# A change to a kernel

A Trainium2 kernel in raw Bass. Each change is traced through the code before it is run; then its result is given, and at the end why.

## The inputs

From the reference program:

~~~python
D_MODEL = 1024
BATCH = 1
SEQ = 512
DEPTH = 2
DEC_BATCH = 8
DEC_SEQ = 8
PAST_LEN = 4096
PAGE_SIZE = 128
H_RET = 4
DK_RET = D_MODEL // 8
DV_RET = D_MODEL // 4
D_RET_QK = H_RET * DK_RET
D_RET_V = H_RET * DV_RET
RET_CHUNK = 128
ROPE_BASE = 10000.0
D_LRU = D_MODEL
N_LRU_BLOCKS = 8
LRU_BLOCK = D_LRU // N_LRU_BLOCKS
CONV_W = 4
RG_C = 8.0
D_FF = 4 * D_MODEL
NORM_EPS = 1e-6
GN_EPS = 1e-5
D_IN = 2 * D_RET_QK + 2 * D_RET_V + 2 * D_LRU + 2 * D_MODEL
kernel_name = 'hybrid_retention_rglru_adaln_step'
_drawn_inputs = setup_inputs
def setup_inputs(seed: int = 0) -> dict:
    key = jax.random.key(seed)
    ks = jax.random.split(key, 32)
    f32 = jnp.float32
    def nrm(k, shape, scale):
        return jax.random.normal(k, shape, f32) * scale
    u = jax.random.uniform(ks[20], (DEPTH, D_LRU), f32, 0.9, 0.999)
    a0 = u ** (1.0 / RG_C)
    lru_lambda = jnp.log(a0) - jnp.log1p(-a0)
    return {
        'x_prompt': nrm(ks[0], (BATCH, SEQ, D_MODEL), 1.0),
        'x_sample': nrm(ks[1], (DEC_BATCH, DEC_SEQ, D_MODEL), 1.0),
        'c_prompt': nrm(ks[2], (BATCH, D_MODEL), 1.0),
        'c_sample': nrm(ks[3], (DEC_BATCH, D_MODEL), 1.0),
        'state_ret': nrm(ks[4], (DEPTH, DEC_BATCH, H_RET, DK_RET, DV_RET), 0.5),
        'state_lru': nrm(ks[5], (DEPTH, DEC_BATCH, D_LRU), 0.5),
        'state_conv': nrm(ks[6], (DEPTH, DEC_BATCH, CONV_W - 1, D_LRU), 1.0),
        'w_ada': nrm(ks[7], (DEPTH, D_MODEL, 6 * D_MODEL), 0.5 * D_MODEL ** -0.5),
        'b_ada': nrm(ks[8], (DEPTH, 6 * D_MODEL), 0.01),
        'norm1_g': 1.0 + nrm(ks[9], (DEPTH, D_MODEL), 0.02),
        'norm2_g': 1.0 + nrm(ks[10], (DEPTH, D_MODEL), 0.02),
        'w_in': nrm(ks[11], (DEPTH, D_MODEL, D_IN), D_MODEL ** -0.5),
        'w_proj_ret': nrm(ks[12], (DEPTH, D_RET_V, D_MODEL), D_RET_V ** -0.5),
        'w_proj_lru': nrm(ks[13], (DEPTH, D_LRU, D_MODEL), D_LRU ** -0.5),
        'w_out': nrm(ks[14], (DEPTH, D_MODEL, D_MODEL), D_MODEL ** -0.5),
        'conv_w': nrm(ks[15], (DEPTH, CONV_W, D_LRU), CONV_W ** -0.5),
        'conv_b': nrm(ks[16], (DEPTH, D_LRU), 0.01),
        'w_rg_a': nrm(ks[17], (DEPTH, N_LRU_BLOCKS, LRU_BLOCK, LRU_BLOCK), LRU_BLOCK ** -0.5),
        'b_rg_a': nrm(ks[18], (DEPTH, D_LRU), 0.01),
        'w_rg_x': nrm(ks[19], (DEPTH, N_LRU_BLOCKS, LRU_BLOCK, LRU_BLOCK), LRU_BLOCK ** -0.5),
        'b_rg_x': nrm(ks[21], (DEPTH, D_LRU), 0.01),
        'lru_lambda': lru_lambda,
        'w_mlp1': nrm(ks[22], (DEPTH, D_MODEL, D_FF), D_MODEL ** -0.5),
        'w_mlp2': nrm(ks[23], (DEPTH, D_FF, D_MODEL), D_FF ** -0.5),
        'final_g': 1.0 + nrm(ks[24], (D_MODEL,), 0.02),
    }
def setup_inputs(seed=0):
    import zlib
    import numpy as np
    out = dict(_drawn_inputs(seed))
    spreads = {}
    factors = {'norm2_g': 4.523, 'b_rg_a': 38.392, 'b_rg_x': 8.0, 'final_g': 8.224}
    for name, (base, spread) in spreads.items():
        noise = np.random.default_rng([zlib.crc32(name.encode()), seed]).standard_normal(out[name].shape)
        drawn = base * np.exp(spread * noise) if base else spread * noise
        out[name] = __import__('jax').numpy.asarray(drawn.astype(out[name].dtype))
    for name, factor in factors.items():
        out[name] = (out[name] * factor).astype(out[name].dtype)
    return out
~~~

## The kernel

This version passes the check below. Parts that the changes do not touch are left out, as marked.

~~~python
from contextlib import ExitStack
import numpy as np
import concourse.bass as bass
from concourse import mybir
F32 = mybir.dt.float32
F32R = mybir.dt.float32r
ALU = mybir.AluOpType
ACT = mybir.ActivationFunctionType
DM, SEQ, DEPTH, DB, DS, PAST = 1024, 512, 2, 8, 8, 4096
HEADS, DK, DV, CHUNK = 4, 128, 256, 128
GELU_CUBE = 0.044715
NORM_EPS, GN_EPS, DEC_W = 1e-6, 1e-5, 4
KT = DM // 128
COLS = 32
HALVES = 64
HALF_P, HALF_S = SEQ // 2, DB * DS // 2
HALF = HALF_P + HALF_S
TOK = 2 * HALF
GROUPS = 1 + DB
# ... lines 20 to 27 left out
NB_S = DB * DS
# ... lines 29 to 31 left out
AT_Q, AT_K, AT_V = 0, 4, 8
AT_MA, AT_G, AT_XL, AT_GL, _, AT_MB, AT_LRU, AT_OUT = (16 + 8 * n for n in range(8))
AT_MLP = AT_OUT + 8
QUARTERS = 4
LAYER_TILES = AT_MLP + QUARTERS * 16
# ... lines 37 to 39 left out
for _name, _w in (("ident", 128), ("mean", 128), ("strips", 96), ("pick", 128), ("cos", TOK), ("sin", TOK), ("qdec", HEADS * (CHUNK + DS)), ("mask", HEADS * CHUNK),
                  ("mask_s", HEADS * NB_S), ("kdm", HEADS * DB // 2), ("kdec", HEADS), ("cdec", HEADS),
# ... lines 42 to 47 left out
class Chain:
    def __init__(self, eng, sem, base):
        self.eng, self.sem, self.base, self.n = eng, sem, base, 0
    def link(self, ins, carry=None):
        self.n += 1
        ins.then_inc(self.sem, 1)
        self.eng.wait_ge(self.sem, self.base + self.n)
        if carry is not None:
# ... lines 56 to 63 stand in the diff
    return tile[:, :, HALF_P:HALF]
def build(nc, stream, ada_in, x_in, c_in, small_in, fg_in, h0_in, conv_in, wrg_in, state_in, const_in,
          y_out, ret_p_out, lru_out, conv_out, ret_s_out):
    ctx = ExitStack()
    with ctx:
        at = [(nc.sbuf_base + 31) // 32 * 32]
        def place(name, shape, dt=F32, offset=None):
            size = int(np.prod(shape[1:])) * 4
            if offset is None:
                offset = at[0]
                at[0] += (size + 31) // 32 * 32
                assert at[0] <= nc.sbuf_usable_end, (name, at[0])
            t = nc.alloc_sbuf_tensor_at(name, shape, dt, offset=offset)
            offs[name] = offset
            return t
        offs = {}
        raw = place("raw", [128, 4, 1024])
        weight_h = place("weight_h", [128, 2, 1024], F32R)
        weight_l = place("weight_l", [128, 2, 1024], F32R)
        x = place("x", [128, KT, TOK])
        h_hi = place("h_hi", [128, KT, TOK], F32R)
        h_lo = place("h_lo", [128, KT, TOK], F32R)
# ... lines 86 to 89 left out
        o_t = place("o_t", [128, KT, TOK], F32, offs["b_hi"])
        tmp = place("tmp", [128, 8, TOK])
        side = place("side", [128, 2, 672])
        v_tok = place("v_tok", [128, SEQ // 128, DM], F32, offs["tmp"])
        v_s = place("v_s", [128, DM], F32, offs["side"])
        lo = offs["b_lo"]
        ada_raw = [place(f"ada_raw{n}", [128, 1024], F32, offs["mix"] + n * 4096) for n in range(4)]
        ada_row = place("ada_row", [128, 512], F32, offs["mix"] + 4 * 4096)
        two_raw = [place(f"two_raw{n}", [128, 1024], F32, at_byte) for n, at_byte in
                   enumerate([offs["qk"] + 2 * TOK * 4 + q * 4096 for q in range(3)] + [offs["side"]])]
        first_raw = [ada_raw] + [[place(f"first_raw{g}_{q}", [128, 1024], F32, offs[home] + q * 4096) for q in range(4)]
                                 for g, home in ((1, "b_hi"), (2, "b_lo"), (3, "h_lo"))]
        x_part = place("x_part", [128, 2, NB_S], F32, offs["side"] + 4096)
        on_p = place("on_p", [128, 2, DV], F32, offs["tmp"] + 4 * 4096)
        p_m = place("p_m", [128, 2, CHUNK], F32, lo + 8192)
        kd_p = place("kd_p", [128, 2, DK], F32, lo + 9216)
        k_st = place("k_st", [128, 2, 2, CHUNK], F32, lo + 10240)
# ... lines 107 to 112 stand in the diff
        o_lo = place("o_lo", [128, KT, TOK], F32R, offs["tmp"])
        lru_t = place("lru_t", [128, 8, TOK], F32, lo)
        s_p = place("s_p", [128, 2, DV], F32, offs["taps"])
        kd_s = place("kd_s", [128, DB // 2, DK], F32, offs["taps"])
# ... lines 117 to 123 left out
        ada = place("ada", [128, 6 * KT, GROUPS])
# ... lines 125 to 148 left out
        ident, mean_w, strips, pick = cst("ident"), cst("mean"), cst("strips"), cst("pick")
        acc = [ctx.enter_context(nc.psum_tensor(f"acc{n}", [128, 2, 512], F32)) for n in range(2)]
        misc = ctx.enter_context(nc.psum_tensor("misc", [128, 4, 512], F32))
        def sem(name):
            return ctx.enter_context(nc.semaphore(name))
        raw_loaded = [sem(f"raw_loaded{n}") for n in range(4)]
        h_split, l_split, tile_done, acc_free = sem("h_split"), sem("l_split"), sem("tile_done"), sem("acc_free")
# ... lines 156 to 161 left out
        first_loaded = [ada_loaded] + [[sem(f"first_loaded{g}_{n}") for n in range(4)] for g in range(1, ADA_PROLOGUE)]
        two_loaded = [sem(f"two_loaded{n}") for n in range(4)]
        ada_used, ada_copied = sem("ada_used"), sem("ada_copied")
# ... lines 165 to 171 stand in the diff
        on_ready, on_turned, o_t_ready, ret_p_stored = sem("on_ready"), sem("on_turned"), sem("o_t_ready"), sem("ret_p_stored")
        state_loaded, state_stored = [sem(f"state_loaded{n}") for n in range(2)], [sem(f"state_stored{n}") for n in range(2)]
        s_stage_ready, s_scores_ready, s_masked_ready = sem("s_stage_ready"), sem("s_scores_ready"), sem("s_masked_ready")
        s_o_ready, s_update_ready, s_state_ready = sem("s_o_ready"), sem("s_update_ready"), sem("s_state_ready")
        s_mv_ready, s_gstd_ready, s_chain, s_on_ready = sem("s_mv_ready"), sem("s_gstd_ready"), sem("s_chain"), sem("s_on_ready")
        s_turned, s_o_t_ready = sem("s_turned"), sem("s_o_t_ready")
# ... lines 178 to 181 left out
        gates_ready, gates_read, r_ready, a_ready, e_ready, e_root = sem("gates_ready"), sem("gates_read"), sem("r_ready"), sem("a_ready"), sem("e_ready"), sem("e_root")
# ... lines 183 to 189 left out
        scaled, s_scaled, spread, spread_kept = sem("scaled"), sem("s_scaled"), sem("spread"), sem("spread_kept")
        c_cleared, strip_ready, hist_ready = sem("c_cleared"), sem("strip_ready"), sem("hist_ready")
        def carry(eng):
# ... lines 193 to 199 stand in the diff
        std, rstd = qk[:, 0, 0:HALF], qk[:, 0, HALF:TOK]
# ... lines 201 to 206 stand in the diff
            return rows[:, :, 1:GROUPS].rearrange("p k (a b) -> p k a b", a=2).unsqueeze(4).to_broadcast([128, KT, 2, DB // 2, DS])
        def column(tile, m):
            return tile[:, m:m + 1, 0:1].rearrange("p o a -> p (o a)")
# ... lines 210 to 215 left out
        def _(sp):
            def load(t, slot):
                sp.dma_start(raw[:, slot, :], stream[bass.ds(t, 1)].rearrange("o p n -> (o p) n")).then_inc(raw_loaded[slot], 16)
            def load_range(lay, first, count):
                with sp.Fori(0, count // 4) as i:
                    for j in range(4):
                        sp.wait_ge(l_split, lay * LAYER_TILES + i * 4 + (first + j + 1))
                        load(lay * LAYER_TILES + i * 4 + (first + j + 4), j)
            def load_ada(n, before):
                for j in range(4):
                    sp.wait_ge(ada_used, before * 4 + j + 1)
                    sp.dma_start(ada_raw[j][:], ada_in[n * 4 + j]).then_inc(ada_loaded[j], 16)
            def load_first(n):
                for j in range(4):
                    sp.dma_start(first_raw[n][j][:], ada_in[(n + 2) % ADA_PROLOGUE * 4 + j]).then_inc(first_loaded[n][j], 16)
            def load_two(n):
                for j in range(4):
# ... lines 233 to 238 stand in the diff
            for t in (2, 3):
                load(t, t)
            sp.dma_start(const[:, NFIRST:NCONST], const_in[:, NFIRST:NCONST]).then_inc(tables_loaded, 16)
            for lay in range(DEPTH):
                if lay == 0:
                    for t in range(AT_MA):
                        load_step(lay, t)
                        if t % 2 == 1 and t < 13:
# ... lines 247 to 253 stand in the diff
                load_ada(n, n - 1 - lay)
                load_two(n + 1)
                load_range(lay, AT_OUT + 4, 4)
                if lay == 0:
                    for qt in range(QUARTERS):
                        for t in range(16):
                            sp.wait_ge(l_split, qt * 16 + (AT_MLP + t + 1))
# ... lines 261 to 268 left out
            for m in range(0, KT, 2):
                sp.wait_ge(y_done if m < 6 else y_rest, m + 1 if m < 6 else m - 5)
                sp.dma_start(y_out[:, m, :], tmp[:, m, :]).then_inc(stored, 16)
        @block.scalar
        def _(act):
# ... lines 274 to 276 left out
            act.dma_start(tmp[:, 0, 0:KT * GROUPS], c_in).then_inc(c_loaded, 16)
# ... lines 278 to 280 left out
            for t in range(2):
                act.dma_start(raw[:, t, :], stream[t]).then_inc(raw_loaded[t], 16)
# ... lines 283 to 290 left out
            A(e_neg, tmp[:, 3, 0:16], ACT.Exp, scale=-1.0).then_inc(setup_act, 1)
            for dst, src in [(fg[:], fg_in), (lru_c[:], h0_in), (conv_c[:], conv_in)]:
                act.dma_start(dst, src).then_inc(params_loaded, 16)
            for t in range(2):
                act.dma_start(wrg[:, t, :], wrg_in[t]).then_inc(wrg_loaded[t], 16)
            def split_h(lay, off, i, j):
                act.wait_ge(tile_done, lay * LAYER_TILES + i * 4 + (off + j + 1))
                act.wait_ge(raw_loaded[(j + 2) % 4], lay * (LAYER_TILES * 4) + i * 16 + 16 * (off // 4 + (j + 2) // 4 + 1))
                A(weight_h[:, j % 2, :], raw[:, (j + 2) % 4, :], ACT.Copy).then_inc(h_split, 1)
            def copied(lay, off, i, j):
                act.wait_ge(acc_free, lay * LAYER_TILES + i * 4 + (off + j + 3))
# ... lines 302 to 305 left out
            def ada_row_out(p):
                act.wait_ge(ada_used, p * 8 + 8)
                A(ada_row[:], misc[:, 2 + p % 2, :], ACT.Copy).then_inc(ada_copied, 1)
            def ada_sum_out(p):
# ... lines 310 to 312 left out
                A(ada_sum[:].rearrange("p (g q) c -> p g q c", g=2), pair[:, :, :, 0:GROUPS], ACT.Copy).then_inc(ada_out_ready, 1)
# ... lines 314 to 316 left out
            def norm_std(n):
                act.wait_ge(mean_ready, n + 1)
                A(std, misc[:, 0, 0:HALF], ACT.Sqrt, bias=eps_n[:]).then_inc(std_ready, 1)
            def scale_tile(m, scale):
                A(prompt(one(tmp, m)), prompt(one(x, m)), ACT.Identity, scale=column(scale, m)).then_inc(scaled, 1)
            def load_root_table():
                A(gstd[:, 0:1], eps_n[:], ACT.Sqrt)
            def high(n, shift_at):
                for m in range(KT):
                    act.wait_ge(xn_ready, n * 9 + (m + 2 if n and m else m + 1))
# ... lines 327 to 333 stand in the diff
                norm_std(n)
                ada_row_out(pair)
                ada_sum_out(pair)
                high(n, shift_at)
            for lay in range(DEPTH):
# ... lines 339 to 361 left out
                        elif t % 4 == 1:
                            ada_sum_out(p)
                for t in range(AT_V):
# ... lines 365 to 375 stand in the diff
                    A(dst, misc[:, 3, :].rearrange("p (c d) -> p c d", c=4), ACT.Copy).then_inc(o_t_ready, 1)
                def store_state(i):
                    act.wait_ge(s_ready, lay * 8 + (i * 4 + 4) + 1)
                    act.dma_start(ret_p_out[bass.ds(lay * 4 + i * 2, 2)].rearrange("h p n -> p h n"), s_p[:]).then_inc(ret_p_stored, 16)
                def load_state(i, e):
                    act.wait_ge(state_stored[e], lay * 32 + i * 16 + 1)
# ... lines 382 to 384 left out
                for t in range(8):
                    i, c = t // 4, t % 4
                    n = lay * 8 + t
                    if t == 4:
                        split_h(lay, AT_MA, zero, t)
# ... lines 390 to 394 left out
                    A(one(mix, zero + t), one(mix, zero + t), ACT.Sigmoid).then_inc(ma_ready, 1)
# ... lines 396 to 401 left out
                def round_gated(m):
                    act.wait_ge(g_gated, lay * 8 + m + 1)
                    A(one(b_hi, m), one(tmp, m), ACT.Copy).then_inc(g_rounded, 1)
                for i in range(2):
                    for j in range(4):
# ... lines 407 to 415 left out
                        A(one(tmp, zero + m), acc[j % 2][:, :, 0:HALF], ACT.Sigmoid).then_inc(g_sig, 1)
# ... lines 417 to 422 left out
                        else:
# ... lines 424 to 427 left out
                            last.then_inc(s_o_t_ready, 1)
                            act.wait_ge(s_state_ready, n * 4 + 4)
                            act.dma_start(ret_s_out[bass.ds(lay, 1), :, bass.ds(i * 2 + e, 1)].rearrange("l b h p n -> p (l b h) n"), s_s[:, e]).then_inc(state_stored[e], 16)
                for m in range(KT):
                    n, a, strip = lay * 8 + m, acc[m % 2][:, :, 0:HALF], side[:, m % 2, 0:STRIP]
                    act.wait_ge(tile_done, lay * LAYER_TILES + (AT_XL + m + 1))
                    act.wait_ge(conv_kept, lay * 8 + max(m - 1, 0) + 1)
                    act.wait_ge(acc_free, lay * LAYER_TILES + (AT_XL + m + 2))
                    A(halves(strip[:, PAD:PAD + SEQ]), prompt(a), ACT.Copy)
                    fresh = strip[:, PAD + SEQ:STRIP].rearrange("p (a b t) -> p a b t", a=2, t=PAD + DS)[:, :, :, PAD:PAD + DS]
                    A(fresh, sample(a).rearrange("p a (b t) -> p a b t", t=DS), ACT.Copy).then_inc(acc_free, 1)
                    split_h(lay, AT_XL, 0, m)
                    act.wait_ge(acc_free, lay * LAYER_TILES + (AT_XL + m + 3))
# ... lines 441 to 446 left out
                def gate_tanh(m):
# ... lines 448 to 452 left out
                    A(halves(t1), misc[:, 2:4, 0:HALF], ACT.Tanh, bias=half_bx[:, lm:lm + 1], scale=0.5).then_inc(gates_read, 1)
# ... lines 454 to 465 left out
                def gelu_square(m):
# ... lines 467 to 470 left out
                    act.wait_ge(acc_free, lay * LAYER_TILES + (AT_GL + 2 * m + 2))
                    A(halves(side[:, m % 2, 0:TOK]), a, ACT.Square)
                    A(halves(g), a, ACT.Copy).then_inc(acc_free, 1)
                def gelu_root(m):
                    act.wait_ge(cube_ready, lay * 8 + m + 1)
                    A(side[:, m % 2, 0:TOK], side[:, m % 2, 0:TOK], ACT.Tanh, scale=0.7978845608028654 * GELU_CUBE).then_inc(gelu_tanh, 1)
                for e in range(2):
                    act.wait_ge(state_stored[e], lay * 32 + 32 + 1)
# ... lines 479 to 488 left out
                with act.Fori(0, 2) as i:
                    for j in range(4):
# ... lines 491 to 493 left out
                        A(one(tmp, m), acc[j % 2][:, :, 0:HALF], ACT.Sigmoid).then_inc(mb_sig, 1)
                        A(one(b_hi, m), one(qk, m), ACT.Copy).then_inc(y_rounded, 1)
# ... lines 496 to 499 left out
                act.wait_ge(tile_done, lay * LAYER_TILES + (AT_LRU + 8))
                for m in range(KT):
                    act.wait_ge(m_ready, lay * 8 + m + 1)
                    A(one(b_hi, zero + m), one(mix, zero + m), ACT.Copy).then_inc(m_rounded, 1)
# ... lines 504 to 519 left out
                for qt in range(QUARTERS):
                    for m in range(8):
# ... lines 522 to 524 left out
                        A(one(b_hi, m), tmp[:, 2 + m % 2, :].rearrange("p (a b) -> p a b", a=2), ACT.Copy).then_inc(u_rounded, 1)
                    if qt == QUARTERS - 1 and lay == 0:
                        act.wait_ge(scales_ready, 2 * lay + 3)
                    for m in range(8):
                        split_h(lay, AT_MLP + 8, qt * 4, m)
                        ada_in_mlp(qt, 8 + m)
                        if qt == QUARTERS - 1 and m:
# ... lines 532 to 534 left out
                            else:
                                A(tmp[:, m - 1, :], x[:, m - 1, :], ACT.Identity, scale=fg[:, m - 1:m]).then_inc(scaled, 1)
# ... lines 537 to 540 left out
            A(tmp[:, KT - 1, :], x[:, KT - 1, :], ACT.Identity, scale=fg[:, KT - 1:KT]).then_inc(scaled, 1)
            norm_std(2 * DEPTH)
            act.wait_ge(spread, 2 * DEPTH + 1)
            A(qk[:, 1, :].rearrange("p (a b) -> p a b", a=2), misc[:, 0:2, 0:HALF], ACT.Copy).then_inc(spread_kept, 1)
# ... lines 545 to 548 left out
            for m in range(1, KT, 2):
                act.wait_ge(y_done if m < 6 else y_rest, m + 1 if m < 6 else m - 5)
                act.dma_start(y_out[:, m, :], tmp[:, m, :]).then_inc(stored, 16)
# ... lines 552 to 557 left out
        def _(dve):
            V = nc.vector
            dve.sem_inc(acc_free, 2)
# ... lines 561 to 593 left out
            def first_split(t):
                dve.wait_ge(raw_loaded[t], 16)
                V.tensor_copy(weight_h[:, t, :], raw[:, t, :]).then_inc(h_split, 1)
                dve.wait_ge(h_split, t + 1)
                V.tensor_tensor(weight_l[:, t, :], raw[:, t, :], weight_h[:, t, :].bitcast(F32), ALU.subtract).then_inc(l_split, 1)
            def split_l(lay, off, i, j):
                dve.wait_ge(h_split, lay * LAYER_TILES + i * 4 + (off + j + 3))
                V.tensor_tensor(weight_l[:, j % 2, :], raw[:, (j + 2) % 4, :], weight_h[:, j % 2, :].bitcast(F32), ALU.subtract).then_inc(l_split, 1)
            def done(lay, off, i, j):
                dve.wait_ge(tile_done, lay * LAYER_TILES + i * 4 + (off + j + 1))
            def copied(lay, off, i, j):
                dve.wait_ge(acc_free, lay * LAYER_TILES + i * 4 + (off + j + 3))
            def root(n):
                dve.wait_ge(std_ready, n + 1)
# ... lines 608 to 618 stand in the diff
                                           ALU.add, ALU.subtract).then_inc(h_ready, 1)
            def norm(n, scale, shift_at):
                scale_samples(n, x, scale)
                if n == 0:
# ... lines 623 to 626 left out
                V.tensor_tensor(samples(tmp), samples(tmp), spread_s.unsqueeze(1).to_broadcast([128, KT, 2, HALF_S]), ALU.mult).then_inc(s_scaled, 1)
                for m in range(KT):
                    dve.wait_ge(scaled, n * KT + m + 1)
                    V.tensor_tensor(prompt(one(tmp, m)), prompt(one(tmp, m)), spread_p, ALU.mult).then_inc(xn_ready, 1)
# ... lines 631 to 637 stand in the diff
                carry(dve)
                def gains(lay, scale, seg, g_at):
                    gb = small[:, bass.ds(lay, 1), g_at:g_at + KT].rearrange("p o k -> p (o k)").unsqueeze(2).to_broadcast([128, KT, GROUPS])
                    V.scalar_tensor_tensor(scale[:], ada[:, seg * KT:(seg + 1) * KT, :], 1.0, gb, ALU.add, ALU.mult).then_inc(scales_ready, 1)
# ... lines 642 to 651 left out
                for off, factor in ((AT_Q, 1.0), (AT_K, DK ** -0.5)):
                    for j in range(4):
                        split_l(lay, off, 0, j)
                        done(lay, off, 0, j)
                        a = acc[j % 2][:, :, 0:HALF]
                        c0 = 4 * (j % 2)
                        t1, t2 = (o_t[:, c0 + q, :].rearrange("p (a b) -> p a b", a=2) for q in range(2))
                        dve.wait_ge(qk_ready, lay * 8 + max(off - AT_Q + j - 1, 0) + 1)
                        V.scalar_tensor_tensor(t1, a, factor, cos, ALU.mult, ALU.mult)
                        V.scalar_tensor_tensor(t2[0:64], a[64:128], factor, sin[64:128], ALU.mult, ALU.mult)
# ... lines 662 to 674 stand in the diff
                        dve.wait_ge(scores_ready, n + 1)
                        for e in range(2):
                            h = i * 2 + e
                            V.tensor_tensor(p_m[:, e, :], misc[:, 0, e * 256:e * 256 + 128], mask[:, bass.ds(h, 1), :].rearrange("p o t -> p (o t)"), ALU.mult)
                            last = V.tensor_scalar(kd_p[:, e, :], misc[:, 0, e * 256 + 128:e * 256 + 256], kdec[:, bass.ds(h, 1)], None, ALU.mult)
                        last.then_inc(masked_ready, 1)
                        done(lay, AT_MA, i, c)
                        V.tensor_copy(one(mix, i * 4 + c), acc[c % 2][:, :, 0:HALF]).then_inc(acc_free, 1)
                        split_l(lay, AT_MA, i, c)
                        dve.wait_ge(o_ready, n + 1 + 1)
                        if c == 0:
                            dve.wait_ge(ret_p_stored, lay * 32 + i * 16 + 1)
# ... lines 687 to 700 left out
                def split_gated(m):
                    dve.wait_ge(g_rounded, lay * 8 + m + 1)
                    V.tensor_tensor(one(o_lo, m), one(tmp, m), one(b_hi, m).bitcast(F32), ALU.subtract).then_inc(o_split, 1)
                for i in range(2):
                    for j in range(4):
# ... lines 706 to 709 left out
                        if j % 2 == 0:
# ... lines 711 to 715 left out
                            dve.wait_ge(ret_p_stored, lay * 32 + 32 + 1)
                            km = kdm[:, bass.ds(h, 1), :].rearrange("p o b -> p (o b)").unsqueeze(2).to_broadcast([NB_S, DB // 2, DK])
                            V.tensor_tensor(kd_s[0:NB_S], kt, km, ALU.mult).then_inc(s_masked_ready, 1)
                        split_l(lay, AT_G, i, j)
                        dve.wait_ge(g_sig, lay * 8 + i * 4 + (j + 1))
                        V.tensor_tensor(one(tmp, m), acc[j % 2][:, :, 0:HALF], one(tmp, m), ALU.mult).then_inc(acc_free, 1)
# ... lines 722 to 727 left out
                        for half in range(2):
                            pair = 2 * half + j % 2
                            s = s_s[:, e, 2 * pair:2 * pair + 2, :].rearrange("p b n -> p (b n)")
                            V.scalar_tensor_tensor(s, s, cdec_s[:, bass.ds(h, 1)], misc[:, 2 + half, :], ALU.mult, ALU.add).then_inc(s_state_ready, 1)
# ... lines 732 to 734 left out
                        if j % 2 == 0:
                            dve.wait_ge(s_gstd_ready, n + 1)
                            ch.link(V.reciprocal(grs[:, 0:1], gstd[:, 0:1]))
                            V.tensor_scalar(on_s[:], o, mv[:, 0, 0:1], grs[:, 0:1], ALU.subtract, ALU.mult).then_inc(s_on_ready, 1)
                for m in range(KT):
# ... lines 740 to 760 left out
                    V.tensor_copy(kept, rows_s[:, :, DS:DS + PAD]).then_inc(conv_kept, 1)
                    if m < 2:
                        split_gated(6 + m)
                def gated_input(m):
                    n = lay * 8 + m
                    _, t0, t1, _, _ = lru_rows(m)
                    dve.wait_ge(gates_read, n + 1 + 1)
                    V.tensor_scalar(t0, t0, 0.5, 0.5, ALU.mult, ALU.add).then_inc(r_ready, 1)
                    V.scalar_tensor_tensor(halves(t1), halves(t1), 1.0, one(qk, m), ALU.add, ALU.mult)
                def root_argument(m):
# ... lines 771 to 774 left out
                    V.scalar_tensor_tensor(t0, t0, 1.0, t2, ALU.add, ALU.mult).then_inc(e_ready, 1)
                def scans(m):
# ... lines 777 to 783 left out
                    first = lambda b: sample(b).rearrange("p a (b t) -> p a b t", t=DS)[:, :, :, 0]
# ... lines 785 to 794 left out
                    V.tensor_copy(lru_c[:, n, 1:GROUPS].rearrange("p (a b) -> p a b", a=2),
                                  sample(h).rearrange("p a (b t) -> p a b t", t=DS)[:, :, :, DS - 1]).then_inc(scans_done, 1)
                def gelu_inner(m):
                    dve.wait_ge(acc_free, lay * LAYER_TILES + (AT_GL + 2 * m + 3))
                    V.scalar_tensor_tensor(side[:, m % 2, 0:TOK], side[:, m % 2, 0:TOK], 1.0 / GELU_CUBE, lru_rows(m)[0], ALU.add, ALU.mult).then_inc(cube_ready, 1)
                def gelu(m):
                    dve.wait_ge(gelu_tanh, lay * 8 + (m + 1))
                    g = lru_rows(m)[0]
                    V.scalar_tensor_tensor(g, side[:, m % 2, 0:TOK], 1.0, g, ALU.add, ALU.mult).then_inc(gelu_ready, 1)
                def gated_scan(m):
                    dve.wait_ge(scans_done, lay * 8 + m + 2)
                    dve.wait_ge(gelu_ready, lay * 8 + m + 2)
                    V.scalar_tensor_tensor(one(qk, m), halves(lru_rows(m)[0]), 0.5, one(qk, m), ALU.mult, ALU.mult).then_inc(y_ready, 1)
                zero = lay * 0
                gated_input(0)
                for m in range(KT):
# ... lines 811 to 815 left out
                    V.tensor_tensor(one(mix, m), acc[1][:, :, 0:HALF], one(mix, m), ALU.mult).then_inc(acc_free, 1)
# ... lines 817 to 822 left out
                with dve.Fori(0, 2) as i:
                    for j in range(4):
# ... lines 825 to 828 left out
                        V.tensor_tensor(one(b_lo, m), one(qk, m), one(b_hi, m).bitcast(F32), ALU.subtract).then_inc(acc_free, 1)
                def merge(i, j):
                    m = i * 4 + j
                    done(lay, AT_LRU, i, j)
                    V.tensor_tensor(one(tmp, m), acc[j % 2][:, :, 0:HALF], one(tmp, m), ALU.mult).then_inc(acc_free, 1)
# ... lines 834 to 896 left out
        def _(pool):
# ... lines 898 to 919 left out
            for lay in range(DEPTH):
# ... lines 921 to 928 left out
                for i in range(2):
                    for c in range(4):
# ... lines 931 to 933 left out
                        cols = slice((c // 2) * HALF + (c % 2) * CHUNK, (c // 2) * HALF + (c % 2) * CHUNK + CHUNK)
# ... lines 935 to 940 left out
                def stage_samples(h):
# ... lines 942 to 944 left out
                    dst = q_sm[:].rearrange("p (a b s) -> p a b s", a=2, s=COLS)[:, :, :, 0:DS]
                    src = sample(one(qk, h)).rearrange("p a (b t) -> p a b t", t=DS)
# ... lines 947 to 950 left out
                def gate_head(h):
                    pool.wait_ge(s_o_t_ready, lay * 4 + h + 1 + 1)
                    for m in (2 * h, 2 * h + 1):
                        pool.wait_ge(acc_free, lay * LAYER_TILES + (AT_G + m + 3))
                        G.tensor_tensor(one(tmp, m), one(tmp, m), one(o_t, m), ALU.mult).then_inc(g_gated, 1)
# ... lines 956 to 960 left out
                pool.wait_ge(acc_free, lay * LAYER_TILES + (AT_LRU + 2))
# ... lines 962 to 964 left out
                for qt in range(QUARTERS):
# ... lines 966 to 968 left out
                    for j in range(8):
                        pool.wait_ge(acc_free, lay * LAYER_TILES + qt * 16 + (AT_MLP + j + 3))
                        G.tensor_tensor(tmp[:, 2 + j % 2, :], tmp[:, j % 2, :], tmp[:, j % 2, :], ALU.mult).then_inc(u_ready, 1)
# ... lines 972 to 979 left out
            for m in range(6, KT):
                G.tensor_tensor(tmp[:, m, :], tmp[:, m, :], qk[:, 1, :], ALU.mult).then_inc(y_rest, 1)
        @block.tensor
        def _(pe):
            M = nc.tensor.matmul
            for one_more in start_at_1["pe"]:
                pe.sem_inc(one_more, 1)
            def stream_tile(lay, off, i, j, rhs_hi, rhs_lo, ready=None):
                pe.wait_ge(l_split, lay * LAYER_TILES + i * 4 + (off + j + 1))
                pe.wait_ge(acc_free, lay * LAYER_TILES + i * 4 + (off + j + 1))
                for k in range(KT):
                    if ready is not None:
                        ready(k)
                    wh = weight_h[:, j % 2, k * 128:(k + 1) * 128]
                    wl = weight_l[:, j % 2, k * 128:(k + 1) * 128]
                    for n, (w, r) in enumerate(((wh, rhs_hi), (wh, rhs_lo), (wl, rhs_hi))):
                        for half in range(2):
                            last = M(acc[j % 2][:, half, 0:HALF], w, r[:, k, half * HALF:(half + 1) * HALF], start=(k == 0 and n == 0), stop=(k == KT - 1 and n == 2))
                last.then_inc(tile_done, 1)
# ... lines 999 to 1004 left out
            def mean_square(n):
                pe.wait_ge(squares_ready, n + 1)
                for h in range(2):
                    rows, cols = strips_of(h)
                    M(misc[rows, 0, 0:HALF], mean_w[:, 0:HALVES], qk[:, 0, cols], start=True, stop=False)
                pe.wait_ge(act_squares, KT // 2 + n)
                for h in range(2):
                    rows, cols = strips_of(h)
# ... lines 1013 to 1020 left out
            def first_mean():
                pe.wait_ge(squares_ready, 1)
                pe.wait_ge(act_squares, KT // 2)
                for m in range(KT):
                    for h in range(2):
                        rows, cols = strips_of(h)
                        last = M(misc[rows, 0, 0:HALF], mean_w[:, 0:HALVES], qk[:, m, cols], start=(m == 0), stop=(m == KT - 1))
                last.then_inc(mean_ready, 1)
            def first_pair(lay, off, n):
                pe.wait_ge(l_split, lay * LAYER_TILES + off + 2)
                pe.wait_ge(acc_free, lay * LAYER_TILES + off + 2)
                for j in range(2):
                    for k in range(KT):
                        if j == 0:
                            pe.wait_ge(h_rounded, n * 9 + k + 2)
# ... lines 1036 to 1038 left out
                for j in range(2):
                    for k in range(KT):
                        if j == 0:
                            pe.wait_ge(h_ready, n * 9 + k + 2)
                        for half in range(2):
                            last = M(acc[j][:, half, 0:HALF], weight_h[:, j, k * 128:(k + 1) * 128], h_lo[:, k, half * HALF:(half + 1) * HALF], start=False, stop=(k == KT - 1))
                    last.then_inc(tile_done, 1)
            pe.wait_ge(setup_dve, 1)
            for lay in range(DEPTH):
                def ada_group(n, loads, slots=ada_raw, loaded=ada_loaded):
# ... lines 1049 to 1051 left out
                    for j in range(4):
                        pe.wait_ge(loaded[j], loads * 16 + 16)
                        for kk in range(2):
                            k = 2 * j + kk
                            cols = slice(COLS * (k % 4), COLS * (k % 4 + 1))
# ... lines 1057 to 1086 left out
                            ada_group(n, n + ADA_SHIFT)
                        elif t % 4 == 1:
                            turn(n // 2)
                first_pair(lay, AT_Q, 2 * lay)
# ... lines 1091 to 1111 stand in the diff
                    for e in range(2):
                        for half in range(2):
                            last = nc.tensor.transpose(misc[:, 3, (2 * e + half) * 128:(2 * e + half + 1) * 128], on_p[:, e, half * 128:(half + 1) * 128], ident)
                    last.then_inc(on_turned, 1)
                for i in range(2):
                    for c in range(4):
                        n = lay * 8 + (i * 4 + c)
                        pe.wait_ge(stage_ready, n + 1)
                        for e in range(2):
                            qc = qk[:, bass.ds(lay * 0 + (i * 2 + e), 1), (c // 2) * HALF + (c % 2) * CHUNK:(c // 2) * HALF + (c % 2) * CHUNK + CHUNK].rearrange("p o t -> p (o t)")
# ... lines 1122 to 1136 stand in the diff
                            M(misc[:, 1, e * 256:e * 256 + 256], p_m[:, e, :], v, start=True, stop=(c == 0))
                            if c:
                                M(misc[:, 1, e * 256:e * 256 + 256], q_st[:, c % 2, e, :], s_p[:, e, :], start=False, stop=True)
                            last = M(misc[:, 2, e * 256:e * 256 + 256], kd_p[:, e, :], v, start=True, stop=True)
                        last.then_inc(o_ready, 1)
                def sample_scores(n, h):
                    pe.wait_ge(s_stage_ready, n + 1)
                    M(misc[0:NB_S, 0, 0:NB_S], k_ss[:], sample(one(qk, h)), start=True, stop=True)
                    nc.tensor.transpose(misc[0:NB_S, 0, 128:256], k_ss[:], ident).then_inc(s_scores_ready, 1)
                def sample_o(n, v):
                    pe.wait_ge(s_masked_ready, n + 1)
                    pe.wait_ge(s_o_t_ready, n + 1)
                    carry(pe)
# ... lines 1150 to 1162 left out
                for i in range(2):
                    for j in range(4):
# ... lines 1165 to 1172 left out
                        if j % 2 == 0:
                            pe.wait_ge(state_loaded[e], lay * 32 + i * 16 + 16)
                            sample_o(n, v_s[0:NB_S, v_cols])
                            pe.wait_ge(o_t_ready, lay * 8 + 8 + 1)
# ... lines 1177 to 1188 left out
                def gates(m):
# ... lines 1190 to 1192 left out
                    pe.wait_ge(gates_read, n + 1)
# ... lines 1194 to 1198 left out
                pe.wait_ge(s_o_t_ready, lay * 4 + 4 + 1)
# ... lines 1200 to 1224 left out
def constants():
# ... lines 1226 to 1230 left out
    half = DK // 2
# ... lines 1232 to 1245 left out
    tok = np.arange(NB_S)
    diff = tok[None, :] - tok[:, None]
    same = (tok[None, :] // DS == tok[:, None] // DS) & (diff >= 0)
    put("mask_s", np.where(same[:, None], np.exp(np.maximum(diff, 0)[:, None] * log_g[None, :, None]), 0.0))
    own = tok[:, None] // DS % (DB // 2) == np.arange(DB // 2)[None, :]
    put("kdm", own[:, None, :] * np.exp((DS - 1.0 - tok % DS)[:, None, None] * log_g[None, :, None]))
    put("kdec", np.exp((CHUNK - 1.0 - idx)[:, None] * log_g[None]))
    put("cdec", np.broadcast_to(np.exp(CHUNK * log_g), (128, HEADS)))
    put("cdec_s", np.broadcast_to(np.exp(DS * log_g), (128, HEADS)))
    put("ident", np.eye(128))
    put("mean", np.full((128, 128), 1.0 / DM))
    put("pick", np.broadcast_to(np.arange(128)[:, None] % HALVES == 0, (128, 128)))
    put("strips", (np.arange(128)[:, None] % COLS == np.arange(96)[None, :]) & (np.arange(96)[None, :] % PAIR < GROUPS))
# ... lines 1259 to 1264 stand in the diff
    a = np.moveaxis(a, -1, 0)
    return np.ascontiguousarray(np.moveaxis(a.reshape((KT, 128) + a.shape[1:]), 0, 1))
def behind_prompt(a):
    return np.ascontiguousarray(np.concatenate([np.zeros_like(a[:, :, :1]), a], axis=2))
def kernel(**inputs):
    import concourse.bacc as bacc
    from concourse.bass_utils import run_bass_kernel_spmd as run
    a = {k: np.asarray(v) for k, v in inputs.items()}
    w = []
# ... lines 1274 to 1280 stand in the diff
            w += [w1[q * 8:(q + 1) * 8], tiles(w2[q * 1024:(q + 1) * 1024])]
    w.append(w[0][:STREAM - DEPTH * LAYER_TILES])
    w_ada = np.concatenate([ada_tiles(a["w_ada"][l]) for l in range(DEPTH)])
    stream = np.concatenate(w)
    xp = per_feature(a["x_prompt"][0]).reshape(128, KT, 2, HALF_P)
    xs = per_feature(a["x_sample"].reshape(NB_S, DM)).reshape(128, KT, 2, HALF_S)
    small = np.concatenate([
        a["b_ada"].reshape(DEPTH, 48, 128), a["norm1_g"].reshape(DEPTH, KT, 128), a["norm2_g"].reshape(DEPTH, KT, 128),
        a["conv_w"].reshape(DEPTH, DEC_W * KT, 128)] + [a[n].reshape(DEPTH, KT, 128) for n in ("conv_b", "b_rg_a", "b_rg_x", "lru_lambda")], axis=1)
    w_rg = np.concatenate([a["w_rg_a"], a["w_rg_x"]], axis=3).reshape(DEPTH * KT, 128, 256)
    arrays = {
        "stream": stream,
        "ada_in": w_ada,
        "x_in": np.ascontiguousarray(np.concatenate([xp, xs], axis=3).reshape(128, KT, TOK)),
# ... lines 1295 to 1319 left out
~~~

## The check

Each version is built for the chip and then run in the instruction-level simulator with its race detector on. The run must end, and the outputs must be finite and agree with the reference within bounds. A version can fail by a data race, a semaphore race, a deadlock, NaN or inf, wrong values, a read of memory that it has not written, or a refusal by the build. The simulator fills memory that was never written with NaN and refuses most reads of bytes that still belong to an earlier tile.

## Change 1, to the kernel above

~~~diff
--- before.py
+++ after.py
@@ -56,8 +56,6 @@
             carry(self.eng)
 def one(buf, m):
     return buf[:, bass.ds(m, 1), :].rearrange("p o (a b) -> p (o a) b", a=2)
-def v_bank(j):
-    return 2 if j >= 6 else 0
 def prompt(tile):
     return tile[:, :, 0:HALF_P]
 def sample(tile):
@@ -107,6 +105,7 @@
         q_st = place("q_st", [128, 2, 2, CHUNK], F32, lo + 12288)
         s_s = place("s_s", [128, 2, DB, DV], F32, lo)
         k_ss = place("k_ss", [128, NB_S], F32, lo + 16640)
+        h_s = place("h_s", [128, KT, NB_S], F32, lo + 16384)
         on_s = place("on_s", [128, DV], F32, lo + 16896)
         wrg = place("wrg", [128, 2, 256])
         taps = place("taps", [128, STRIP])
@@ -165,7 +164,7 @@
         ada_turned, ada_out_ready, ada_ready, scales_ready = sem("ada_turned"), sem("ada_out_ready"), sem("ada_ready"), sem("scales_ready")
         squares_ready, square_chain, mean_ready, std_ready = sem("squares_ready"), sem("square_chain"), sem("mean_ready"), sem("std_ready")
         rstd_ready, xn_ready, h_rounded, h_ready = sem("rstd_ready"), sem("xn_ready"), sem("h_rounded"), sem("h_ready")
-        qk_ready, v_turned, v_ready = sem("qk_ready"), sem("v_turned"), sem("v_ready")
+        qk_ready, v_done, v_odd, v_ready = sem("qk_ready"), sem("v_done"), sem("v_odd"), sem("v_ready")
         ma_ready = sem("ma_ready")
         stage_ready, scores_ready, masked_ready = sem("stage_ready"), sem("scores_ready"), sem("masked_ready")
         o_ready, s_ready, mv_ready, gstd_ready, norm_chain = sem("o_ready"), sem("s_ready"), sem("mv_ready"), sem("gstd_ready"), sem("norm_chain")
@@ -193,7 +192,7 @@
             eng.sem_inc(waited, 1)
         start_at_1 = {
             "dve": (x_mlp, x_mixed, qk_ready, conv_kept, lru_u_ready, scans_done, y_ready, gelu_ready, s_ready),
-            "act": (v_ready, o_t_ready, s_o_t_ready, gates_read, state_stored[0], state_stored[1], ret_p_stored),
+            "act": (o_t_ready, s_o_t_ready, gates_read, state_stored[0], state_stored[1], ret_p_stored),
             "pe": (o_ready, s_o_ready),
             "pool": (o_split,),
         }
@@ -201,6 +200,8 @@
         spread_p, spread_s = misc[:, 0:2, 0:HALF_P], misc[:, 0:2, HALF_P:HALF]
         def samples(tile):
             return tile[:].rearrange("p k (a c) -> p k a c", a=2)[:, :, :, HALF_P:HALF]
+        def tmp_s(n):
+            return samples(tmp) if n % 2 else h_s[:].rearrange("p k (a c) -> p k a c", a=2)
         def by_sample(tile):
             return samples(tile).rearrange("p k a (b t) -> p k a b t", t=DS)
         def to_samples(rows):
@@ -233,6 +234,8 @@
                     sp.dma_start(two_raw[j][:], ada_in[n * 4 + j]).then_inc(two_loaded[j], 16)
             def load_step(lay, t):
                 sp.wait_ge(l_split, lay * LAYER_TILES + (t + 1))
+                if t >= AT_V:
+                    sp.wait_ge(tile_done, lay * LAYER_TILES + (t + 1))
                 load(lay * LAYER_TILES + (t + 4), t % 4)
             for n in range(ADA_PROLOGUE):
                 load_first(n)
@@ -247,7 +250,9 @@
                             n = ADA_PROLOGUE + t // 2
                             load_ada(n, n - 1)
                 else:
-                    load_range(lay, 0, AT_MA)
+                    load_range(lay, 0, AT_V)
+                    for t in range(AT_V, AT_MA):
+                        load_step(lay, t)
                 load_range(lay, AT_MA, AT_OUT + 4 - AT_MA)
                 n = lay * ADA_GROUPS + ADA_JOINT
                 sp.wait_ge(m_split, lay * KT + KT)
@@ -327,7 +332,7 @@
                     A(prompt(one(h_hi, m)), prompt(one(tmp, m)), ACT.Identity, bias=column(ada, m + shift_at)).then_inc(h_rounded, 1)
                     if m == 0:
                         act.wait_ge(xn_ready, n * 9 + (2 if n else 9))
-                        A(samples(h_hi), samples(tmp), ACT.Copy).then_inc(h_rounded, 1)
+                        A(samples(h_hi), tmp_s(n), ACT.Copy).then_inc(h_rounded, 1)
             def joint(n, pair, scale, shift_at):
                 square_last(n)
                 scale_tile(KT - 1, scale)
@@ -365,11 +370,12 @@
                     split_h(lay, AT_Q, 0, t)
                     ada_between(t)
                 for j in range(8):
+                    if j % 4 == 3:
+                        for c in range(4):
+                            act.wait_ge(v_done, lay * 8 + j - 3 + c + 1)
+                            A(v_tok[:, c, j // 4 * 512:j // 4 * 512 + 512], acc[c // 2][:, c % 2, :], ACT.Copy).then_inc(acc_free, 1)
                     split_h(lay, AT_V, 0, j)
                     ada_between(AT_V + j)
-                    act.wait_ge(v_turned, lay * 8 + j + 1)
-                    A(v_tok[:, :, j * 128:(j + 1) * 128], misc[:, v_bank(j), :].rearrange("p (c d) -> p c d", c=4), ACT.Copy)
-                    A(v_s[0:NB_S, j * 128:(j + 1) * 128], misc[0:NB_S, v_bank(j) + 1, 0:128], ACT.Copy).then_inc(v_ready, 1)
                 def o_evac(i, c, n):
                     act.wait_ge(on_turned, n + 1)
                     dst = o_t[:, bass.ds(i * 4, 4), (c // 2) * HALF + (c % 2) * CHUNK:(c // 2) * HALF + (c % 2) * CHUNK + CHUNK]
@@ -608,11 +614,12 @@
                 V.reciprocal(rstd, std).then_inc(rstd_ready, 1)
             def scale_samples(n, source, scale):
                 V.tensor_tensor(by_sample(tmp), by_sample(source), to_samples(scale), ALU.mult).then_inc(s_scaled, 1)
-            def shift_samples(shift_at):
-                V.tensor_tensor(by_sample(tmp), by_sample(tmp), to_samples(ada[:, shift_at:shift_at + KT, :]), ALU.add).then_inc(xn_ready, 1)
+            def shift_samples(n, shift_at):
+                dst = tmp_s(n).rearrange("p k a (b t) -> p k a b t", t=DS)
+                V.tensor_tensor(dst, by_sample(tmp), to_samples(ada[:, shift_at:shift_at + KT, :]), ALU.add).then_inc(xn_ready, 1)
             def low(n, shift_at):
                 dve.wait_ge(h_rounded, n * 9 + 2)
-                V.tensor_tensor(samples(h_lo), samples(tmp), samples(h_hi).bitcast(F32), ALU.subtract).then_inc(h_ready, 1)
+                V.tensor_tensor(samples(h_lo), tmp_s(n), samples(h_hi).bitcast(F32), ALU.subtract).then_inc(h_ready, 1)
                 for m in range(KT):
                     dve.wait_ge(h_rounded, n * 9 + (m + 2 if m else 1))
                     V.scalar_tensor_tensor(prompt(one(h_lo, m)), prompt(one(tmp, m)), column(ada, m + shift_at), prompt(one(h_hi, m)).bitcast(F32),
@@ -631,7 +638,7 @@
                     if m == (0 if n else KT - 1):
                         dve.wait_ge(s_scaled, 2 * n + 2)
                         dve.wait_ge(ada_ready, (2 if n == 0 else lay * ADA_PAIRS + 4) + 2)
-                        shift_samples(shift_at)
+                        shift_samples(n, shift_at)
                 low(n, shift_at)
             for lay in range(DEPTH):
                 dve.wait_ge(x_mlp, lay * 32 + 1)
@@ -662,13 +669,15 @@
                         V.scalar_tensor_tensor(t2[64:128], a[0:64], factor, sin[0:64], ALU.mult, ALU.mult).then_inc(acc_free, 1)
                         copied(lay, off, 0, j)
                         V.tensor_tensor(qk[:, off - AT_Q + j, :], o_t[:, c0, :], o_t[:, c0 + 1, :], ALU.add).then_inc(qk_ready, 1)
-                with dve.Fori(0, 2) as i:
-                    for j in range(4):
-                        done(lay, AT_V, i, j)
-                        dst = o_t[:, 2 + j % 2, :]
-                        V.tensor_copy(dst[:, 0:SEQ].rearrange("p (a b) -> p a b", a=2), prompt(acc[j % 2]))
-                        V.tensor_copy(dst[:, SEQ:TOK].rearrange("p (a b) -> p a b", a=2), sample(acc[j % 2])).then_inc(acc_free, 1)
-                        split_l(lay, AT_V, i, j)
+                for j in range(8):
+                    if j % 4 == 3:
+                        half = j // 4
+                        v_half = v_s[0:NB_S, half * 512:half * 512 + 512]
+                        done(lay, AT_V, 0, j)
+                        V.tensor_copy(v_half, misc[NB_S:2 * NB_S, half, :]).then_inc(v_odd, 1)
+                        dve.wait_ge(v_odd, lay * 2 + half + 1)
+                        V.tensor_tensor(v_half, misc[0:NB_S, half, :], v_half, ALU.add).then_inc(v_ready, 1)
+                    split_l(lay, AT_V, 0, j)
                 for i in range(2):
                     for c in range(4):
                         n = lay * 8 + i * 4 + c
@@ -1091,21 +1100,37 @@
                 for t in range(2, AT_V):
                     stream_tile(lay, AT_Q, 0, t, h_hi, h_lo)
                     ada_between(t)
-                def turn_v(n, j):
-                    pe.wait_ge(acc_free, n[0] + (j + 3))
-                    pe.wait_ge(v_ready, n[1] + j + 1)
-                    src = o_t[:, 2 + j % 2, :]
-                    bank = v_bank(j)
-                    for c in range(4):
-                        nc.tensor.transpose(misc[:, bank, c * 128:(c + 1) * 128], src[:, c * 128:(c + 1) * 128], ident)
-                    nc.tensor.transpose(misc[0:NB_S, bank + 1, 0:128], src[:, SEQ:TOK], ident).then_inc(v_turned, 1)
-                n = (lay * LAYER_TILES + AT_V, lay * 8)
+                def v_chunk(j, c):
+                    first, last_k = j % 4 == 0, j % 4 == 3
+                    cols = slice((c // 2) * HALF + (c % 2) * CHUNK, (c // 2) * HALF + (c % 2) * CHUNK + CHUNK)
+                    if first:
+                        pe.wait_ge(acc_free, lay * LAYER_TILES + AT_V + (c // 2 + 1 if j == 0 else c + 3))
+                    for kk in range(2):
+                        k = 2 * (j % 4) + kk
+                        wh, wl = (w[:, j % 2, kk * 512:(kk + 1) * 512] for w in (weight_h, weight_l))
+                        t_hi, t_lo = (one(t, k).rearrange("p a b -> p (a b)")[:, cols] for t in (h_hi, h_lo))
+                        for n, (t, w) in enumerate(((t_hi, wh), (t_hi, wl), (t_lo, wh))):
+                            last = M(acc[c // 2][:, c % 2, :], t, w, start=(first and kk == 0 and n == 0), stop=(last_k and kk == 1 and n == 2))
+                    if last_k:
+                        last.then_inc(v_done, 1)
+                    return last
+                def v_samples(j):
+                    for kk in range(2):
+                        k = 2 * (j % 4) + kk
+                        last = M(misc[NB_S * kk:NB_S * (kk + 1), j // 4, :], h_s[:, k, :], raw[:, j % 4, kk * 512:(kk + 1) * 512], start=(j % 4 == 0), stop=(j % 4 == 3))
+                    return last
                 for j in range(8):
-                    stream_tile(lay, AT_V, 0, j, h_hi, h_lo)
-                    if j:
-                        turn_v(n, j - 1)
+                    pe.wait_ge(l_split, lay * LAYER_TILES + (AT_V + j + 1))
+                    for c in range(2):
+                        v_chunk(j, c)
+                    if j % 4 != 3:
+                        v_samples(j)
+                    for c in range(2, 4):
+                        last = v_chunk(j, c)
+                    if j % 4 == 3:
+                        last = v_samples(j)
+                    last.then_inc(tile_done, 1)
                     ada_between(AT_V + j)
-                v_base = n
                 def turn_o(n):
                     pe.wait_ge(on_ready, n + 1)
                     pe.wait_ge(o_t_ready, n + 1)
@@ -1122,15 +1147,13 @@
                             M(misc[:, 0, e * 256:e * 256 + 128], k_st[:, c % 2, e, :], qc, start=True, stop=True)
                             last = nc.tensor.transpose(misc[:, 0, e * 256 + 128:e * 256 + 256], k_st[:, c % 2, e, :], ident)
                         last.then_inc(scores_ready, 1)
-                        if n == lay * 8:
-                            turn_v(v_base, 7)
                         stream_tile(lay, AT_MA, lay * 0, 4 * i + c, h_hi, h_lo)
                         if i or c:
                             turn_o(lay * 8 + (i * 4 + c - 1))
                         pe.wait_ge(masked_ready, n + 1)
                         if n == lay * 8:
-                            pe.wait_ge(v_ready, lay * 8 + 8 + 1)
-                            carry(pe)
+                            pe.wait_ge(acc_free, lay * LAYER_TILES + AT_MA + 2)
+                            pe.wait_ge(v_ready, lay * 2 + 2)
                         pe.wait_ge(s_ready, n + 1)
                         for e in range(2):
                             v = v_tok[:, c, bass.ds(lay * 0 + (i * 512 + e * 256), 256)]
@@ -1259,6 +1282,8 @@
     return t
 def tiles(w):
     return w.reshape(KT, 128, -1, 128).transpose(2, 1, 0, 3).reshape(-1, 128, 1024)
+def token_major(w):
+    return w.reshape(4, 2, 128, 2, 512).transpose(3, 0, 2, 1, 4).reshape(-1, 128, 1024)
 def ada_tiles(w):
     return w.reshape(4, 2, 128, ADA_GROUPS, 512).transpose(3, 0, 2, 1, 4).reshape(-1, 128, 1024)
 def per_feature(a):
@@ -1274,7 +1299,7 @@
     for l in range(DEPTH):
         z = a["w_in"][l]
         cut = lambda lo, hi: tiles(z[:, lo:hi])
-        w += [cut(0, 2048), cut(5120, 6144), cut(2048, 3072), cut(3072, 4096), np.stack([cut(4096, 5120), tiles(a["w_proj_ret"][l])], axis=1).reshape(-1, 128, 1024),
+        w += [cut(0, 1024), token_major(z[:, 1024:2048]), cut(5120, 6144), cut(2048, 3072), cut(3072, 4096), np.stack([cut(4096, 5120), tiles(a["w_proj_ret"][l])], axis=1).reshape(-1, 128, 1024),
               cut(6144, 7168), tiles(a["w_proj_lru"][l]), tiles(a["w_out"][l])]
         w1, w2 = tiles(a["w_mlp1"][l]), a["w_mlp2"][l]
         for q in range(QUARTERS):
~~~

### Trace

1. The hunks, in order.
- `v_bank` is removed.
- `h_s` [128, 8, 64] F32 is placed at `lo + 16384`.
- Semaphore `v_turned` becomes `v_done` and `v_odd`, and `v_ready` loses its start increment.
- `tmp_s(n)` is added: `h_s` for even n, the sample columns of `tmp` for odd n.
- `load_step` also waits on `tile_done` for t >= 8. Layer 1 loads tiles 8 to 15 with `load_step`.
- `high`, `low` and `shift_samples` use `tmp_s(n)`.
- ACT copies four `acc` banks to `v_tok` at j = 3 and 7.
- DVE sums two halves of `misc` bank 0 or 1 into `v_s`.
- PE computes V with tokens as the stationary operand. Samples go in plain F32 from `h_s` and `raw`.
- The first o matmul waits on `acc_free` and `v_ready`, and `carry(pe)` goes.
- The host packs V with `token_major`.

2. Host layout. `reshape(4, 2, 128, 2, 512).transpose(3, 0, 2, 1, 4)` gives (column half, k pair, partition, kk, column). Tile j therefore holds column half j // 4, with k = 2*(j%4)+kk at columns kk*512 onward. `v_chunk` and `v_samples` use exactly this k and this slice. `cut(0, 1024)` gives 8 tiles and V gives 8, as `cut(0, 2048)` gave 16. Closed.

3. Operands of `v_chunk`. `one(t, k)` is [128, 2, 288], merged to 576 contiguous elements. The slices for c = 0..3 start at 0, 128, 288 and 416, and all are prompt tokens. The stationary is 128 columns and the moving is 512 F32R. The output is one whole 2 KiB bank, `acc[c // 2][:, c % 2, :]`. `start` is set only at j%4 = 0, kk = 0, n = 0, and `stop` at the last product. Four groups are open at once, each in its own bank, so no clear of written-bits touches another group.

4. Operands of `v_samples`. Stationary `h_s[:, k, :]` is 64 columns F32, and moving `raw` is 512 F32. Outputs are partitions 0-63 for kk = 0 and 64-127 for kk = 1. Both start at j%4 = 0. Does the second start clear the first group's bits? The Trainium skill's PSUM page says a first matmul clears the bank only on the 32-partition quadrants that it writes. These quadrants are disjoint, so the first group survives.

5. `acc_free` by hand, layer 0. It starts at 2, and eight Q/K tiles bring it to 10.
- At j = 0, c = 0 and 1 wait for 9 (tiles 0..6 drained, so `acc[0]` is free). c = 2 and 3 wait for 10 (`acc[1]` free).
- At j = 4, chunk c waits for 8 + c + 3, which is 11 to 14. ACT's copies add exactly 11, 12, 13, 14.
- At j = 7 ACT brings it to 18.
- MA tile 0 waits for 17, which covers chunks 0, 1 and 2, and it writes `acc[0]`.

6. Can `acc_free >= 18` be met by DVE's MA copy rather than by ACT's chunk 3? DVE reaches that copy after `split_l(lay, AT_V, 0, 7)`, which waits `h_split >= 18`. ACT makes that increment in `split_h(lay, AT_V, 7)`, behind the four copies. The skill's PSUM page gives ScalarE a strict FIFO queue, and increments attached to engine instructions fire on completion. ACT's eighth V increment therefore comes first. MA tile 1 on `acc[1]` waits for the same 18 and is safe as well.

7. `v_done` rises four times per half. ACT waits `lay * 8 + j - 3 + c + 1`: 1..4, then 5..8, then 9..16 in layer 1. `tile_done` rises once per j: on chunk 3 for j%4 != 3, otherwise on the last sample matmul. Matmuls complete in order, so it covers all reads of `weight_h`, `weight_l` and `raw`.

8. Weight slots. `split_h` at j waits `tile_done` of tile j before it overwrites slot j%2. `split_l` waits for that `h_split`, so it too follows the tile, although its own `done` is gone for most j. Closed.

9. `raw` is now read by PE. Tile 8+j sits in slot j%4. The load of t+4 into slot t%4 waits `tile_done >= t + 1` for t = 8..15, in both layers. PE's read is behind `l_split`, which follows the DVE read, the ACT read and `raw_loaded`. No overwrite is possible.

10. Does the later load cause a cycle? Raw tile 12 is issued after tile 8 and is needed by the split after tile 10. Tile 15 is issued after tile 11 and needed after tile 13. The ADA loads follow odd t, so that at t = 9 now follows tile 9. The lines choosing PE's group per t are left out. PE calls `ada_between` from t = 2, six loads are issued at t = 1..11, and a turn comes at t%4 = 1. This fits groups at t = 2, 4, .. 12, under which the load made at t = 9 is used after tile 10. Nothing printed shows a cycle.

11. ACT and DVE order around j = 3. PE's tile 11 needs `split_l` at j = 1. Its tile 12 needs `split_l` at j = 2, both before the new blocking waits. Tile 12 then waits for ACT's copies, which need only tile 11. No cycle.

12. `misc` banks. DVE reads bank 0 after tile 11 and then does `split_l` at j = 3, which PE's tile 13 needs. The later scores write to bank 0 therefore comes after the read. Meanwhile tile 12 writes sample sums to bank 1. After tile 15 DVE reads bank 1 while scores go to bank 0. The first write of bank 1 (o) waits `v_ready >= lay * 2 + 2`, and DVE increments that twice per layer. `ada_row_out` reads only banks 2 and 3. The banks of `turn` are left out. The old V used banks 0 and 1 through j = 5 beside it, but transiently, so this is not proof.

13. The DVE pair. `tensor_copy` moves PSUM partitions 64-127 to SBUF 0-63, a 64-partition shift like the rope's `t2[0:64], a[64:128]`. The add has one PSUM input and one SBUF input, which is legal. The same-engine read after write is guarded by `v_odd`: 1, 2, then 3, 4.

14. `h_s` lifetime. It covers `lo` bytes 16384..18432, exactly the tail of an 8*576*4 buffer. `s_s` and `first_raw[2]` end at 16384, and `q_st` ends at 14336. `shift_samples` writes it before `xn_ready`, and ACT reads it for `h_hi`. DVE's `h_ready` increments come later and PE waits on them in `first_pair`. In layer 1 the MLP reads of `b_lo` precede the write, because the norm needs x from the last tiles.

15. `k_ss` (16640) and `on_s` (16896) overlap `h_s`. `on_s` is written after sample o, long after V. Pool writes `k_ss` in `stage_samples`, and its waits and call site are left out. Its definition stands behind the eight-chunk staging loop, whose two-slot `k_st` needs PE to have consumed earlier chunks. That puts it after tile 15 if the call follows that loop. Placements in lines 117 to 123 are unseen.

16. `v_tok` and `v_s`. ACT writes `v_tok` over `tmp` at j = 3, after PE saw all nine `h_ready`, so DVE's last read of `tmp` is past. `v_s` fills `side` bytes 0..4096, below `x_part`. PE's o matmul waits `acc_free` 18 for `v_tok` and `v_ready` for `v_s`.

17. The removed `carry(pe)` only increments `waited`. Both new waits still stand on the PE queue before the matmuls. Later reads of `v_s` are also behind DVE increments that follow `v_ready`. Whether the extra increment mattered is not shown.

18. Weighing. No printed line yields a fault. The riskiest new access is PE's read of `raw` and `h_s` during V. It is closed for `raw` by `sp.wait_ge(tile_done, ...)`, and for `h_s` likely by the place of Pool's `k_ss` write behind the staged heads. The residue is unseen Pool waits and the ADA turn's bank. The forecast is a pass.

Verdict before the run: it passes the check (chance of passing: 82 in 100).

### Result

The version passed the check. It also gave the right result on a Trainium2 chip.

## Why change 1 passed

A near version failed with a data race:

~~~text
RaceCondition: Single-core race (core 0)
READ(weight_h_50) without proper synchronization with prior op WRITE(weight_h_50) which is Activation instruction #52, but this READ is only synchronized with Activation instructions through #51.
Prior Instruction I-815 : ACT Activation wait:S[raw_loaded2]>=48 out=[dt.float32r@weight_h_50_set:[[2048, 128], [1, 1024]]] in=[dt.float32@raw_49_set+2048:[[4096, 128], [1, 1024]], 0, 1, 0] func=ActivationFunctionType.Copy  update:S[h_split]++1
[cut]
~~~

From that version to this one:

~~~diff
--- before.py
+++ after.py
@@ -1114,4 +1114,5 @@
                     if last_k:
                         last.then_inc(v_done, 1)
+                    return last
                 def v_samples(j):
                     for kk in range(2):
@@ -1124,7 +1125,7 @@
                         v_chunk(j, c)
                     if j % 4 != 3:
-                        last = v_samples(j)
+                        v_samples(j)
                     for c in range(2, 4):
-                        v_chunk(j, c)
+                        last = v_chunk(j, c)
                     if j % 4 == 3:
                         last = v_samples(j)
~~~

The easiest place to break is the point where PE hands back a weight slot. `split_h` waits `tile_done` and then overwrites `weight_h[:, j % 2, :]`, so here the increment must ride on the last matmul of the tile that reads that slot or on a later matmul. For j%4 != 3 the order is chunks 0 and 1, `v_samples(j)`, then chunks 2 and 3. Here `last = v_chunk(j, c)`, with `return last`, puts `last.then_inc(tile_done, 1)` on chunk 3. At j%4 == 3 the samples come last and carry it.

In the near version `last` stayed on `v_samples(j)`, so `tile_done` rose with chunks 2 and 3 still to read the weights. The message names ACT's Copy into `weight_h` with `wait:S[raw_loaded2]>=48`. In `split_h` with AT_V and j = 0 that wait is 16 * (8 // 4 + 0 + 1) = 48 on slot 2: tile 10 going into weight slot 0, released by tile 8. The reader's instruction is cut from the message; likely it is chunk 2 or 3 of tile 8.

The deciding rule comes from the code and the message: a slot may be rewritten only once its last reader is known complete, here by a wait for an increment attached to that reader or to a later matmul. The Trainium skill's TensorE page supplies the other half, that matmuls complete in program order, so one increment on the last covers the rest.

The trace in hindsight. The forecast was right. Steps 7 and 8 decided it: `tile_done` rises "on chunk 3 for j%4 != 3, otherwise on the last sample matmul", and `split_h` and `split_l` follow it. One detail of step 1 is false: in layer 1 `load_step` runs for t = 8..15 and so loads tiles 12 to 19, as step 9's t + 4 has it. The forecast did not rest on it, and the other steps hold on recount. Step 18 ranked `raw` and `h_s` as the riskiest reads, while the near version broke on `weight_h`, already closed in step 8. Step 10 guessed PE's ADA schedule, step 12 left the banks of `turn` open, step 15 assumed where `stage_samples` is called, and step 17 left the effect of `carry(pe)` unshown. The pass shows no deadlock and no reported race on those points in this run; the left-out lines that order them remain unseen.

To carry over. When a change interleaves two kinds of matmul on one weight slot, check for every branch that the slot-release increment hangs on the matmul issued last. An increment on an earlier matmul leaves the later reads uncovered.
